# A change to a kernel

A Trainium2 kernel in raw Bass. Each change is traced through the code before it is run; then its result is given, and at the end why.

## The inputs

From the reference program:

~~~python
D_MODEL = 1024
BATCH = 1
SEQ = 256
DEPTH = 2
N_BRANCH = 4
HEAD_DIM = 64
BRANCH_WIDTH = D_MODEL // N_BRANCH
N_HEADS = BRANCH_WIDTH // HEAD_DIM
NORM_EPS = 1e-6
RW_DECAY_LORA = 64
RW_AAA_LORA = 64
RW_GATE_LORA = 128
RW_DECAY_SCALE = 0.606531
RW_LN_EPS = 64e-5
SB_BLOCK = 128
RET_CHUNK = 128
RET_GN_EPS = 1e-5
ROPE_BASE = 10000.0
CONV_WIDTH = 31
CONV_LN_EPS = 1e-5
D_FF = 2816
N_EXPERTS = 8
TOP_K = 2
D_FF_EXPERT = 1408
MOE_BLOCK = 256
RW_IN = 3 * BRANCH_WIDTH + RW_DECAY_LORA + RW_AAA_LORA + RW_GATE_LORA
SB_IN = 3 * BRANCH_WIDTH
RET_IN = 4 * BRANCH_WIDTH
CONV_IN = 2 * BRANCH_WIDTH
N_IN = RW_IN + SB_IN + RET_IN + CONV_IN
MIX_SPLITS = [RW_IN, RW_IN + SB_IN, RW_IN + SB_IN + RET_IN]
RW_SPLITS = [BRANCH_WIDTH, 2 * BRANCH_WIDTH, 3 * BRANCH_WIDTH,
             3 * BRANCH_WIDTH + RW_DECAY_LORA, 3 * BRANCH_WIDTH + RW_DECAY_LORA + RW_AAA_LORA]
RMS_EPS = 1e-6
ROPE_THETA = 500000.0
SSD_HEAD_DIM = 64
SSD_D_INNER = D_MODEL
SSD_GROUPS = 4
def setup_inputs(seed=0):
    out = dict(first_inputs(seed))
    for name, value in second_inputs(seed + 1).items():
        if name != "x":
            out[name + "_2"] = value
    return out
def setup_inputs(seed=0):
    import zlib
    import numpy as np
    out = dict(_drawn_inputs(seed))
    spreads = {}
    factors = {'rw_k_k': 3.319,
     'rw_ln_b': 8.0,
     'sb_q_norm': 2.706,
     'conv_b': 6.321,
     'conv_ln_b': 8.0,
     'even_conv_b_2': 6.727,
     'even_q_norm_2': 8.0,
     'even_k_norm_2': 8.0,
     'odd_norm_w_2': 6.285,
     'odd_q_norm_2': 8.0,
     'odd_k_norm_2': 8.0}
    for name, (base, spread) in spreads.items():
        noise = np.random.default_rng([zlib.crc32(name.encode()), seed]).standard_normal(out[name].shape)
        drawn = base * np.exp(spread * noise) if base else spread * noise
        out[name] = jnp.asarray(drawn.astype(out[name].dtype))
    for name, factor in factors.items():
        out[name] = (out[name] * factor).astype(out[name].dtype)
    return out
~~~

## The kernel

This version passes the check below. Parts that the changes do not touch are left out, as marked.

~~~python
import concourse.bass as bass
from concourse import mybir
from contextlib import ExitStack
from collections import namedtuple
import numpy as np
F = mybir.dt.float32
U32 = mybir.dt.uint32
I32 = mybir.dt.int32
R = mybir.dt.float32r
ALU = mybir.AluOpType
ACT = mybir.ActivationFunctionType
AX = mybir.AxisListType
T = 256
# ... lines 14 to 18 left out
RAW = 6
# ... lines 20 to 53 left out
    for key, half, width in (("pr", 32, 64), ("pp", 8, 16)):
# ... lines 55 to 70 left out
    put("cp", np.tile(c, (2, 1)))
    put("sp", np.tile(s, (2, 1)))
    put("cpe", np.tile(c[:, PLACE], (2, 1)))
    put("spe", np.tile(s[:, PLACE], (2, 1)))
# ... lines 75 to 127 left out
MUL, ADD, SUB, MAX, MIN = ALU.mult, ALU.add, ALU.subtract, ALU.max, ALU.min
# ... lines 129 to 131 left out
    for piece in loads(w)[0]:
# ... lines 133 to 143 left out
SETS = (2, 2, 2, 1, 1, 1, 1, 1)
DENSE = 2
GROUPS = ((2,), (3, 4), (5, 6), (7,))
CHUNKS = ((0, 512), (512, 512), (1024, 384))
HALVES = (slice(0, 64), slice(64, 128))
def loads(w):
    out, at = [], {}
    def piece(name, j, src):
        at[name, j] = len(out)
        out.append(Load(src, src.shape[0] // 128, src.shape[1], None, sum(z.turn is None for z in out)))
    def expert_piece(name, j, W, r0, r1, c0, c1, turn):
        at[name, j] = len(out)
        out.append(Load(W[:, r0:r1, c0:c1], (r1 - r0) // 128, c1 - c0, turn, sum(z.turn == turn for z in out)))
    def cols(name, W, c0, c1):
        for j, c in enumerate(range(c0, c1, 256)):
            piece(name, j, W[:, c:min(c + 256, c1)])
    def mix(l):
        W = w["w_in"][l]
# ... lines 162 to 172 left out
    def up(name, w1, w3, j, nt):
        for k, W in ((1, w1), (3, w3)):
            piece(f"{name}.{k}", j, W[:, 256 * j:min(256 * j + 256, 128 * nt)])
# ... lines 176 to 184 left out
    def expert_up(p, ch):
        c0, width = CHUNKS[ch]
# ... lines 187 to 190 left out
        for half in range(2):
# ... lines 192 to 203 left out
    W = w["even_w_in_2"][0]
    cols("exbc", W, 1024, 3072)
# ... lines 206 to 213 stand in the diff
    cols("oqk", W, 0, 2048)
    cols("ov", W, 2048, 3072)
    cols("og", W, 3072, 4096)
    for k in range(4):
        piece("oo.2", k, w["odd_w_out_2"][0][256 * k:256 * k + 256, :])
# ... lines 219 to 222 left out
    def up(self, engine, *name):
        self.count[engine] += 1
        if name:
            assert name not in self.table, name
            self.table[name] = engine, self.count[engine]
        return self.sems[engine], 1
    def on(self, *name):
        engine, value = ("PE", 1) if self.known is None else self.known[name]
        return self.sems[engine], value
    def now(self, engine):
        return self.sems[engine], self.count[engine]
class Rehearsal:
    def then_inc(self, sem, n):
        return self
    def wait_ge(self, sem, n):
        return self
# ... lines 239 to 242 left out
def build(nc, w, shapes, cst, par, xT, outT):
    ctx = ExitStack()
    with ctx:
# ... lines 246 to 264 left out
        LOADS, li = loads({k: np.broadcast_to(np.float32(0), n) for k, n in shapes.items()})
# ... lines 266 to 268 left out
        v_in = [sem(f"placed_values_landed{i}") for i in range(2)]
        warm, first_half, c0_in, par_in, c1_in, c2_in, lora_in, out_done, expert_half = (
            sem(k) for k in ("warm_zeros", "first_half_landed", "c0_landed", "par_landed", "c1_landed", "c2_landed", "lora_landed", "out_landed", "expert_half_landed"))
        sems = {"PE": sem("tensor_done"), "V": sem("vector_done"), "A": sem("scalar_done"), "G": sem("gpsimd_done")}
        counts = [Counts(sems)]
        def up(engine, *name):
            return counts[0].up(engine, *name)
        def on(*name):
            return counts[0].on(*name)
        def now(engine):
            return counts[0].now(engine)
# ... lines 280 to 296 left out
        def c(k, p=128, p0=0):
            g, o, n = where[k]
            return CT[g][p0:p0 + p, o:o + n]
        def pc(k, j=0, p0=0, p1=128):
            o, n = poff[k]
            return P_[p0:p1, o + j:o + j + 1]
# ... lines 303 to 308 left out
        ident = c("id")
# ... lines 310 to 317 left out
        def mm(e, out, l, r, start):
            return e.matmul(out, l, r, start=start, stop=True, skip_group_check=True)
# ... lines 320 to 328 left out
        def stt(e, out, a, s, b, o0, o1):
            return e.scalar_tensor_tensor(out=out, in0=a, scalar=s, in1=b, op0=o0, op1=o1)
        def ts(e, out, a, s1, s2, o0, o1=None):
            return e.tensor_scalar(out, a, s1, None, o0) if o1 is None else e.tensor_scalar(out, a, s1, s2, o0, o1)
        def tanh2(e, out, x, bias=0.0):
            return e.activation(out, x, ACT.Tanh, bias=bias, scale=0.5)
        def copy(e, out, x, scale=1.0):
            return e.activation(out, x, ACT.Copy, scale=scale)
# ... lines 337 to 343 left out
            e.tensor_tensor(a, a, x, MUL).then_inc(*up("V"))
# ... lines 345 to 349 left out
            e.tensor_tensor(a, a, x, MUL).then_inc(*up("V"))
# ... lines 351 to 354 left out
        def sums(e, cols_, tiles):
# ... lines 356 to 359 left out
        def spread(e, b, rs, js):
            for q, j in enumerate(js):
                for i in range(2):
                    for h in range(2):
                        last = mm(e, b[64 * h:64 * h + 64, T * q + 128 * i:T * q + 128 * i + 128],
                                  rs[:, i, j, h:h + 1].broadcast_to([128, 64]), ident, True)
            return last
# ... lines 367 to 395 left out
        def round_part(e, i, q):
            z, to = in_halves(i, q, (parts_of(i)[0], raw_of(i)))
            copy(e, to[0], to[1]).then_inc(*up("A", z % "hi", i))
        def pool_free(e):
            if now("G")[1]:
                e.wait_ge(*now("G"))
        odd_late = [li["og", 2], li["og", 3]] + [li["oo.2", j] for j in range(4)]
        even_late = [li["eg", 0], li["eg", 1]] + [li["eo.2", j] for j in range(6)]
        pool_pieces = {li["xd", (p, half, 2)] for p in range(8) for half in range(2)} | set([] + odd_late)
        def rest_piece(e, i, engine):
            if engine == "G":
                pool_free(e)
            for q in range(2 if i in HALVED else 1):
                rest_part(e, i, q, engine)
# ... lines 410 to 434 left out
        def token(e, i, blk, b):
            wv, n = wts(i), LOADS[i].n
            if blk == 0:
                e.wait_ge(*on("lo", i))
            for k in range(8):
                last = mm3(e, b[:, 0:n], cut(H, lambda z: z[:, k, 128 * blk:128 * blk + 128]), cut(wv, lambda z: z[:, k, :]), k == 0)
            last.then_inc(*(up("PE", "used", i) if blk else up("PE", "half", i)))
# ... lines 442 to 453 left out
            e.tensor_tensor(SQ[:, 0:2, :], SQ[:, 0:2, :], SQ[:, 2 * j:2 * j + 2, :], ADD).then_inc(*up("V", "joined", n, j))
# ... lines 455 to 477 left out
        def begin_pe(e, n, pieces, between=None):
# ... lines 479 to 534 left out
            e.tensor_tensor(H[1][:, k:k + 2, :], tmp[:, k:k + 2, :], H[0][:, k:k + 2, :].bitcast(F), SUB).then_inc(*up("V", "H lo", n, k))
# ... lines 536 to 551 left out
        ar = Arena(0)
# ... lines 553 to 555 left out
        own = ar.at
# ... lines 557 to 566 left out
        Gm, Ym, AR = rw(2, 4, 256), rw(2, 4, 64), rw(2, 4, 2, 64)
# ... lines 568 to 604 left out
        def bulk_pe(e, l):
            def one(name, j, u):
# ... lines 607 to 611 left out
                column_tile(e, p, bank_of(u), H, 1).then_inc(*up("PE", "used", p))
# ... lines 613 to 728 left out
                e.tensor_tensor(BP[i][1], BV[i], BP[i][0].bitcast(F), SUB).then_inc(*up("V", "branch lo", l, i))
# ... lines 730 to 759 left out
                e.tensor_tensor(Mo, Mo, v, ADD).then_inc(*up("V", "merged", l, n))
# ... lines 761 to 798 left out
        def stick_dve(e, l):
# ... lines 800 to 816 left out
            for h in range(4):
                u, w_ = s_u[h % 2], s_w[h % 2]
# ... lines 819 to 830 left out
        def stick_act(e, l):
# ... lines 832 to 836 left out
            for h in range(4):
                u, w_ = s_u[h % 2], s_w[h % 2]
# ... lines 839 to 916 left out
            e.tensor_tensor(d, y, y, MUL).then_inc(*up("V", "heads squares", *key))
# ... lines 918 to 925 left out
            e.tensor_tensor(y, y, two(b), MUL).then_inc(*up("V"))
# ... lines 927 to 934 left out
            e.tensor_tensor(c_up[:, :, 30:286], acc, d, MUL).then_inc(*up("V"))
# ... lines 936 to 940 left out
                    e.wait_ge(sems["V"], now("V")[1] - 1)
# ... lines 942 to 948 left out
            e.tensor_tensor(d, acc, acc, MUL).then_inc(*up("V", "conv squares", l))
# ... lines 950 to 957 left out
            e.tensor_tensor(acc, acc, b[:, 0:T].unsqueeze(1).broadcast_to([128, 2, T]), MUL).then_inc(*up("V"))
# ... lines 959 to 974 left out
                e.tensor_tensor(s_, r_tm, r_t2, ADD).then_inc(*up("V", "rotated", l, i))
# ... lines 976 to 982 left out
                e.tensor_tensor(u[:, 0:256], b2[:, 0:256], dk, MUL).then_inc(*up("V"))
                e.tensor_tensor(u[:, 256:384], b2[:, 256:384], dk[:, 0:128], MUL).then_inc(*up("V", "ret masked", l, h))
# ... lines 985 to 1020 left out
        def rwkv_pe(e, l):
# ... lines 1022 to 1098 left out
            for q in range(4):
                o, j = 64 * (q % 2), q // 2
                hs = slice(o, o + 64)
                W, U = rtmp[hs, 0, :], rtmp[hs, 1, :]
# ... lines 1103 to 1135 left out
        def rwkv_act(e, l):
# ... lines 1137 to 1176 left out
            for q in range(4):
                hs = HALVES[q % 2]
                W, U = rtmp[hs, 0, :], rtmp[hs, 1, :]
# ... lines 1180 to 1192 left out
        def rwkv_dve(e, l):
# ... lines 1194 to 1199 left out
            e.tensor_tensor(rd[:, 6:8, :], pz[:, 6:8, 0:T], pz[:, 6:8, 1:T + 1], SUB).then_inc(*up("V"))
# ... lines 1201 to 1206 left out
            e.tensor_tensor(rd[:, 0:6, :], pz[:, 0:6, 0:T], pz[:, 0:6, 1:T + 1], SUB).then_inc(*up("V"))
# ... lines 1208 to 1226 left out
            e.tensor_tensor(rtmp, kk, kk, MUL).then_inc(*up("V", "kk squares", l))
            e.wait_ge(*on("Pi", l))
            e.tensor_tensor(cum, cum, sig, SUB).then_inc(*up("V", "decay before", l))
# ... lines 1230 to 1239 left out
            e.tensor_tensor(k, k, rtmp, MUL).then_inc(*up("V"))
# ... lines 1241 to 1243 left out
            e.tensor_tensor(kk, kk, two(b6), MUL).then_inc(*up("V"))
            e.wait_ge(*now("V"))
            e.tensor_tensor(be, kk, aa, MUL).then_inc(*up("V"))
            e.wait_ge(*now("V"))
            e.tensor_tensor(be, be, Pi, MUL).then_inc(*up("V", "beta", l))
            e.tensor_tensor(ka, k, Pi, MUL).then_inc(*up("V", "kappa", l))
# ... lines 1250 to 1254 left out
                e.tensor_tensor(AR[:, i, :, 0, :], ch(kk)[:, i], ch(Pm)[:, i], MUL).then_inc(*up("V"))
                e.tensor_tensor(AR[:, i, :, 1, :], ch(r)[:, i], ch(Pp)[:, i], MUL).then_inc(*up("V", "AR", l, i))
            yield
            e.wait_ge(*on("bonus sums", l))
            e.tensor_tensor(bon, two(b7), v, MUL).then_inc(*up("V", "bon", l))
# ... lines 1260 to 1272 left out
                    e.tensor_copy(Ym8[HALVES[q]], eye).then_inc(*up("V"))
                    e.tensor_copy(Xm[HALVES[q]], eye).then_inc(*(up("V", "eye", l) if q else up("V")))
# ... lines 1275 to 1281 left out
                    e.tensor_tensor(Am, m3(Gm)[:, :, 0:64], msk, MUL).then_inc(*up("V", "level mask", l, lv + 1))
                e.wait_ge(*on("X product", l, lv))
                e.tensor_tensor(Xm, Xm, eight(bx), SUB).then_inc(*up("V"))
                e.wait_ge(*on("Y product", l, lv))
                e.tensor_tensor(Ym8, Ym8, eight(by), SUB).then_inc(*up("V", "Y", l, lv))
                yield
            for q in range(4):
                hs = HALVES[q % 2]
                W = rtmp[hs, 0, :]
# ... lines 1291 to 1293 left out
                    e.tensor_tensor(W, W, b6[hs, 0:256], SUB).then_inc(*up("V", "W", l, q))
# ... lines 1295 to 1300 left out
                        e.tensor_tensor(St, St, ps, ADD).then_inc(*up("V"))
# ... lines 1302 to 1312 left out
            e.tensor_tensor(cum, cum, bon, ADD).then_inc(*up("V"))
            e.wait_ge(*now("V"))
            e.tensor_tensor(cum, cum, gg, MUL).then_inc(*up("V", "branch", l, 0))
# ... lines 1316 to 1325 left out
            e.tensor_tensor(Am, m3(Gm)[:, :, 0:64], msk, MUL).then_inc(*up("G", "level mask", l, 0))
# ... lines 1327 to 1495 left out
        def down_pe(e, name, part, j, nt, first, banks=B[4:8]):
# ... lines 1497 to 1560 left out
            e.tensor_tensor(hid[1][:, 2 * j:2 * j + m, :], v, hid[0][:, 2 * j:2 * j + m, :].bitcast(F), SUB).then_inc(*up("V", "hid lo", name, j))
        def add_X(e, n, j, value, ready):
            e.wait_ge(*ready)
            e.tensor_tensor(X[:, 2 * j:2 * j + 2, :], X[:, 2 * j:2 * j + 2, :], value, ADD).then_inc(*up("V", "added", n, j))
# ... lines 1565 to 1623 left out
        GROUP_OF = {p: g for g, ps in enumerate(GROUPS) for p in ps}
# ... lines 1625 to 1723 left out
            e.tensor_copy(m_lg, B[5][:, 0:16].rearrange("p (i e) -> p i e", i=2)).then_inc(*up("V"))
# ... lines 1725 to 1731 left out
            e.tensor_copy(m_fx, m_idx).then_inc(*up("V"))
# ... lines 1733 to 1737 left out
            e.tensor_tensor(m_sel, m_s1, m_s2, ADD).then_inc(*up("V", "selected"))
# ... lines 1739 to 1741 left out
            e.tensor_tensor(m_gs[:, :, 0:1], m_mx[:, :, 1:2], m_mx[:, :, 0:1], SUB).then_inc(*up("V"))
            e.wait_ge(*now("V"))
            e.tensor_tensor(m_gs[:, :, 0:1], m_gs[:, :, 0:1], rt2[1][:, 0:2].unsqueeze(2), MUL).then_inc(*up("V", "logit gap"))
# ... lines 1745 to 1753 left out
            e.tensor_copy(m_who, m_int.bitcast(U32)).then_inc(*up("V"))
            e.wait_ge(*on("ranks"))
            e.tensor_tensor(m_v, B[5][:, 16:32].rearrange("p (i e) -> p i e", i=2), m_sel, MUL).then_inc(*up("V"))
# ... lines 1757 to 1784 left out
        def places_dve(e, g):
# ... lines 1786 to 1789 left out
            for blk in range(2):
                for n, p in enumerate(GROUPS[g]):
                    w_ = 128 * SETS[p]
# ... lines 1793 to 1854 left out
        def turn_hidden_dve(e, p, ch, s, b):
            m = CHUNKS[ch][1] // 128
            e.wait_ge(*on("hid hi", p, ch, s))
            if (p, s) in PACKED:
                part = m_hid[s][0][:, 4 * ch:4 * ch + m, :]
# ... lines 1860 to 1877 left out
        def expert_up_pe(e, p, ch, k, h):
            i = li["xu", (p, ch, k, h)]
            wv, width, g = wts(i), CHUNKS[ch][1], GROUP_OF[p]
# ... lines 1881 to 2039 left out
        def moe_act(e):
# ... lines 2041 to 2045 left out
            for p in range(9):
                jobs = turn_jobs(p)
                for i in range(STEPS):
                    piece = turn_piece(p, i)
                    if piece is not None:
# ... lines 2051 to 2058 left out
                        elif piece[0] == "xu":
                            _, ch, k, h = piece[1]
                            for s in range(SETS[p] if h else 0):
                                t, width = unit[p, ch, s], CHUNKS[ch][1]
# ... lines 2063 to 2100 left out
        def packed_dve(e, p, ch, k, s):
            t, width = unit[p, ch, s], CHUNKS[ch][1]
# ... lines 2103 to 2117 left out
        def moe_dve(e):
# ... lines 2119 to 2123 left out
            for p in range(9):
# ... lines 2125 to 2127 left out
                for i in range(STEPS):
                    piece = turn_piece(p, i)
                    if piece is not None:
# ... lines 2131 to 2137 left out
                        elif piece[0] == "xu":
                            _, ch, k, h = piece[1]
                            for s in range(SETS[p] if h else 0):
                                t, width = unit[p, ch, s], CHUNKS[ch][1]
# ... lines 2142 to 2178 left out
        def qk_evac(e, i, u, b, raw, sq, f0, placed):
            rounds(e, i)
            e.wait_ge(*on("used", i))
            for q in range(2):
# ... lines 2183 to 2185 left out
                copy(e, dst, src).then_inc(*(up("A", "raw", i) if q else up("A")))
            if u >= 2:
                e.wait_ge(*on("head sums", i - 2))
            e.wait_ge(*on("raw", i))
            e.activation(sq[u % 2], raw[:, f0:f0 + 2, :], ACT.Square).then_inc(*up("A", "out", i))
        def qk_sums(e, i, n, f0, sq):
# ... lines 2192 to 2195 left out
            last.then_inc(*up("PE", "head sums", i))
        def qk_factors(e, i, n, name):
            r, x, a = (z[:, 0:4 * n] for z in (rt_[1], rt_[0], rt_[2]))
            e.wait_ge(*on("head sums", i))
            ts(e, x, B[7][:, 0:4 * n], 1.0 / 64, EPS, MUL, ADD).then_inc(*up("V"))
# ... lines 2201 to 2204 left out
            ts(e, rv_[:, :, 0:n // 2, :], rv_[:, :, 0:n // 2, :], -0.125, None, MUL).then_inc(*up("V", "factors", name))
        def turn_pe(e, name, tiles, banks2, tmps, n):
# ... lines 2207 to 2258 stand in the diff
                    case = cases[t]
                    for a in case.after:
                        e.wait_ge(*on(*a))
                    if t >= 3:
                        e.wait_ge(*on("attended", name, t - 3))
                    if t >= 2:
                        e.wait_ge(*on("weights by key", name, t - 2, 1))
                    for at, n, qs, keys, _, _ in case.parts:
                        for hh in range(2):
                            last = mm(e, case.banks[hh][:, at:at + n], qs(hh), keys(hh), True)
                    last.then_inc(*up("PE", "scores", name, t))
# ... lines 2270 to 2289 stand in the diff
                    last.then_inc(*up("PE", "values", name, t - 2))
                yield
        def attend_dve(e, name, cases, z):
            for t in range(len(cases) + 2):
                if t < len(cases):
                    case, m = cases[t], z.m[t % 2]
                    e.wait_ge(*on("scores", name, t))
                    for hh in range(2):
                        v = z.v[t % 2][hh]
                        if t >= 2:
                            e.wait_ge(*on("weights turned", name, t - 2, hh))
                        for at, n, _, _, f_, mask in case.parts:
                            stt(e, v[:, at:at + n], case.banks[hh][:, at:at + n], f_(hh), mask, MUL, ADD).then_inc(*up("V"))
                        e.wait_ge(*now("V"))
                        for k, (at, n) in enumerate(case.sums):
                            last = e.tensor_reduce(m[:, 0, hh, k:k + 1], v[:, at:at + n], AX.X, MIN)
# ... lines 2306 to 2317 stand in the diff
                if t < len(cases):
                    m = z.m[t % 2]
                    for hh in range(2):
                        e.wait_ge(*on("weights", name, t, hh))
                        e.reciprocal(m[:, 2, hh, :], m[:, 1, hh, :]).then_inc(*up("V", "one over sum", name, t, hh))
                    yield
        def last_rest(e, name, cases):
# ... lines 2325 to 2330 left out
        def attend_act(e, name, cases, z):
            for t in range(len(cases) + 2):
                if t < len(cases):
                    case, m = cases[t], z.m[t % 2]
                    for hh in range(2):
                        v = z.v[t % 2][hh]
                        e.wait_ge(*on("top", name, t, hh))
                        for k, (at, n) in enumerate(case.sums):
                            last = exp(e, v[:, at:at + n], v[:, at:at + n], scale=-1.0, bias=m[:, 0, hh, k:k + 1], accum_out=m[:, 1, hh, k:k + 1])
                            last.then_inc(*(up("A", "weights", name, t, hh) if k == len(case.sums) - 1 else up("A")))
                if 1 <= t <= len(cases):
                    n = 128 * len(cases[t - 1].blocks)
                    if t >= 3:
                        e.wait_ge(*on("values", name, t - 3))
                    for hh in range(2):
                        e.wait_ge(*on("weights turned", name, t - 1, hh))
# ... lines 2347 to 2359 stand in the diff
                    copy(e, hi, whole).then_inc(*up("A", "hid hi", name, j))
                yield
        def out_pe(e, name, part, nt, banks):
            for j in range(nt // 2):
                down_pe(e, name, part, j, nt, j == 0, banks)
# ... lines 2365 to 2386 left out
        e_tmps = [tuple(ea(T) for _ in range(3)) for _ in range(2)]
        gt_at = ea.at
        e_gt = ea(2, T)
        e_vn = [ea(2, T), e_gt]
# ... lines 2391 to 2400 left out
        e_tiles = []
        for hp in range(4):
            e_tiles += [(4 * g + hp, "eqn", False) for g in range(3)] + [(12 + 4 * g + hp, "ekn", True) for g in range(3)]
        e_tmps = [e_tmps[s % 2] for s in range(len(e_tiles))]
# ... lines 2405 to 2407 left out
        def even_case(hp, i):
            own = slice(128 * i, 128 * i + 128)
            def part(g, at, n, ks, mask):
                return (at, n, lambda hh: e_raw[HALVES[hh], 4 * g + hp, own], lambda hh: e_raw[HALVES[hh], 12 + 4 * g + hp, ks],
                        lambda hh: e_rs[:, i, 4 * g + hp, hh:hh + 1], mask)
            def val(g, blk):
                return lambda hh: e_v[:, blk, 64 * (8 * g + 2 * hp + hh):64 * (8 * g + 2 * hp + hh) + 64]
            placed = lambda z: z[:, hp, :].rearrange("p (m a) -> p a m", a=4)[:, 2 * i:2 * i + 2, :]
            after = [("turned", "even", 6 * hp + 5)]
            u = 2 * hp + i
# ... lines 2418 to 2424 stand in the diff
                         part(2, 384, 128, own, dm[:, 640:768])],
                        [(0, 512)], [0] * 4, [(val(0, 0), 0, 128, 0), (val(0, 1), 128, 128, 0), (val(1, i), 256, 128, 0), (val(2, i), 384, 128, 0)],
# ... lines 2427 to 2430 left out
        def y_act(e):
            for j in range(4):
# ... lines 2433 to 2438 stand in the diff
            for j in range(4):
                e.wait_ge(*on("hid hi", "eo", j))
# ... lines 2441 to 2464 stand in the diff
                column_tile(e, p, b, H, 0)
                yield
                column_tile(e, p, b, H, 1).then_inc(*up("PE", "used", p))
                if name == "eqk" and j:
                    qk_sums(e, p - 1, 24, 2 * j - 2, e_sq[(j - 1) % 2])
                yield
# ... lines 2471 to 2485 stand in the diff
                    rounds(e, p)
                yield
                if name == "eqk":
                    qk_evac(e, p, j, b, e_raw, e_sq, 2 * j, True)
                else:
                    silu_act(e, p, b, e_gt2)
# ... lines 2492 to 2498 stand in the diff
            rests(e, p)
# ... lines 2500 to 2509 stand in the diff
                yield
                if name == "eqk":
                    rests(e, p)
                    yield
                    if j == 11:
                        qk_factors(e, p, 24, "even")
# ... lines 2516 to 2518 left out
        def ssd_pe(e):
            def group_sums(g):
# ... lines 2521 to 2524 left out
                last.then_inc(*up("PE", "ssd sums", g))
# ... lines 2526 to 2530 left out
            last.then_inc(*up("PE", "dt turned"))
# ... lines 2532 to 2623 left out
        def ssd_dve(e):
# ... lines 2625 to 2637 left out
            for h in range(17):
                g = h // 4
                if h < 16:
                    u, b = e_u[h % 2], B[(1, 0)[h % 2]]
                    if h % 4 == 0:
                        if h:
                            e.wait_ge(*on("ssd weights", h - 1))
# ... lines 2645 to 2650 left out
                    ts(e, u[:, 0:256], b[:, 0:256], tokd[:, 1, 0, h:h + 1], 0.0, SUB, MIN).then_inc(*up("V"))
                    ts(e, u[:, 256:384], b[:, 128:256], tokd[:, 1, 1, h:h + 1], 0.0, SUB, MIN).then_inc(*up("V", "decay gap", h))
                    e.wait_ge(*on("decay", h))
                    e.wait_ge(*on("CB masked", g))
                    e.tensor_tensor(u, u, cbm, MUL).then_inc(*up("V", "ssd weights", h))
                if h >= 2 and h % 2 == 0:
                    f = h // 2 - 1
                    e.wait_ge(*on("ssd product", h - 1))
                    stt(e, xbc[:, f, :], xbc[:, f, :], pc("eds", f), B[2][:, 0:T], MUL, ADD).then_inc(*up("V", "ssd out", f))
# ... lines 2660 to 2664 left out
            e.wait_ge(*on("ssd sums", 3))
            ts(e, x, B[3][:, 0:8], 1.0 / 256, EPS, MUL, ADD).then_inc(*up("V"))
# ... lines 2667 to 2669 left out
            e.wait_ge(*on("ssd wide"))
            for f in range(8):
# ... lines 2672 to 2681 stand in the diff
            for u in range(3, 13):
                name, j = CONV[u]
# ... lines 2684 to 2694 left out
        def even_act(e):
# ... lines 2696 to 2700 left out
            for u in range(14):
                if u < 13:
# ... lines 2703 to 2706 left out
                    e.wait_ge(*on("used", p))
# ... lines 2708 to 2737 left out
        def even_dve(e):
# ... lines 2739 to 2752 left out
            for u in range(13):
# ... lines 2754 to 2775 left out
                else:
                    e.wait_ge(*on("silu", p))
                    stt(e, zs[:, 2 * j:2 * j + 2, :], e_gt, 1.0, two(B[u % 8]), ADD, MUL).then_inc(*up("V", "out", p))
                    if j == 0:
                        ts(e, dtT, dtT, pc("edt", 0, 0, 16), None, ADD).then_inc(*up("V", "dt biased"))
                    if j == 2:
                        step_sizes_dve(e)
            e.wait_ge(c2_in, 16)
            e.tensor_copy(one_hot, ident[0:16, 0:16]).then_inc(*up("V"))
# ... lines 2785 to 2799 left out
        def even_pool(e):
            e.wait_ge(*on(*x_done(4, 3)))
            for z in e_pad:
# ... lines 2803 to 2810 stand in the diff
        o_sq = [o_oT[:, 0:2, :], o_oT[:, 2:4, :]]
        o_tmps = [tuple(oa(T) for _ in range(3)) for _ in range(2)]
# ... lines 2813 to 2817 left out
        o_tiles = []
        for hp in range(8):
            o_tiles += [(hp, "oqn", False), (8 + hp, "okn", True)]
        o_tmps = [o_tmps[s % 2] for s in range(len(o_tiles))]
        def odd_case(hp):
            ca = c("ca")
            def part(i, at, mask):
# ... lines 2825 to 2829 left out
            after = [("turned", "odd", 2 * hp + 1)]
            if hp == 2:
                after.append(("out", li["ov", 3], 0))
            return Case(after, ((B[0], B[2], B[4])[hp % 3], (B[1], B[3])[hp % 2]),
                        [part(0, 0, ca[:, 128:256]), part(1, 128, ca)], [(0, 128), (128, 256)], [0, 1, 1],
                        [(val(0), 0, 256, 0), (val(1), 256, 128, 128)], o_oT[:, hp, :], o_g[:, hp, :],
                        (hp // 2, o_oThi[:, f2, :], (o_oT[:, f2, :], o_oTlo[:, f2, :])) if hp % 2 else None)
# ... lines 2837 to 2843 stand in the diff
        def odd_free(u):
            name, j = ODDP[u - 1 if ODDP[u][0] == "og" else u - 4 if u in (4, 5) else u - 2]
            return ("out", li[name, j], 1 if ODDP[u][0] == "og" else u % 2) if name == "ov" else ("out", li[name, j])
        def oddp_pe(e):
            for u, (name, j) in enumerate(ODDP[3:], 3):
# ... lines 2849 to 2860 left out
                else:
# ... lines 2862 to 2864 left out
                    column_tile(e, p, b, H, 1).then_inc(*up("PE", "used", p))
# ... lines 2866 to 2913 left out
        def odd_act(e):
# ... lines 2915 to 2920 left out
            for j in range(3):
                e.wait_ge(*on("raw", li["oqk", j]))
                if j == 2:
                    e.wait_ge(*on("head sums", li["oqk", 0]))
                e.activation(o_sq[j % 2], o_raw[:, 2 * j:2 * j + 2, :], ACT.Square).then_inc(*up("A", "out", li["oqk", j]))
            walk(ODD, reciprocals=True, bulk=oddp_act(e), A=attend_act(e, "oo", o_cases, o_z), O=out_act(e, "oo", 8))
        def odd_dve(e):
# ... lines 2928 to 2932 left out
            for j in range(3):
                widened(e, 5, li["oqk", j], o_raw[:, 2 * j:2 * j + 2, :], B[4 + j]).then_inc(*up("V", "raw", li["oqk", j]))
            walk(ODD, reciprocals=True, bulk=oddp_dve(e), Q=turn_dve(e, "odd", o_tiles, (B[6], B[7]), o_tmps, o_raw),
                 A=attend_dve(e, "oo", o_cases, o_z), L=last_rest(e, "oo", o_cases), O=out_dve(e, "oo", 8))
# ... lines 2937 to 2944 stand in the diff
            ffn_pe(e)
            mix_pe(e, 1)
# ... lines 2947 to 2967 left out
            even_pool(e)
            odd_pool(e)
# ... lines 2970 to 2980 stand in the diff
            for j in (2, 3):
                e.dma_start(X[:, 2 * j:2 * j + 2, :], x_quarter(j)).then_inc(x_in[j], 16)
            e.dma_start(raw_of(0)[:, 1024:2048], fixed_w[0][:, 1024:2048]).then_inc(landed[0], 16)
            who = {}
            for i, piece in enumerate(LOADS):
                if i == 0:
                    continue
                if piece.turn is not None and piece.turn not in who:
                    e.wait_ge(*on("experts known"))
                    who[piece.turn] = e.value_load(m_int[0:1, piece.turn:piece.turn + 1], min_val=0, max_val=7)
                if i == 2:
# ... lines 2992 to 2997 stand in the diff
                    if i - RAW == li[f"rw{l}", 0]:
                        e.wait_ge(*on("lora pad", l))
# ... lines 3000 to 3008 stand in the diff
                else:
                    src = expert_w[bass.ds(who[piece.turn], 1), piece.place].rearrange("x p n -> p (x n)")
                if i == FIRST:
                    e.dma_start(raw[:, 0:1024], src[:, 0:1024]).then_inc(expert_half, 16)
                    e.dma_start(raw[:, 1024:2048], src[:, 1024:2048]).then_inc(landed[i % RAW], 16)
                    continue
                e.dma_start(raw, src[:, 0:piece.kt * piece.n]).then_inc(landed[i % RAW], 16)
# ... lines 3016 to 3047 left out
~~~

## The check

Each version is built for the chip and then run in the instruction-level simulator with its race detector on. The run must end, and the outputs must be finite and agree with the reference within bounds. A version can fail by a data race, a semaphore race, a deadlock, NaN or inf, wrong values, a read of memory that it has not written, or a refusal by the build. The simulator fills memory that was never written with NaN and refuses most reads of bytes that still belong to an earlier tile.

## Change 1, to the kernel above

~~~diff
--- before.py
+++ after.py
@@ -206,8 +206,12 @@
     cols("edt", W, 3072, 3200)
     cols("ez", W, 0, 1024)
     cols("eqk", W, 3088, 6160)
-    cols("ev", W, 6160, 7696)
-    cols("eg", W, 7696, 8208)
+    for j in (0, 2, 4):
+        piece("ev", j, W[:, 6160 + 256 * j:6416 + 256 * j])
+    piece("eg", 0, W[:, 7696:7952])
+    for j in (1, 3, 5):
+        piece("ev", j, W[:, 6160 + 256 * j:6416 + 256 * j])
+    piece("eg", 1, W[:, 7952:8208])
     for k in range(6):
         piece("eo.2", k, w["even_w_out_2"][0][256 * k:256 * k + 256, :])
     W = w["odd_w_in_2"][0]
@@ -2207,52 +2211,42 @@
             r = factor_view(rt_, n)
             e.wait_ge(*on("factors", name))
             for s in range(len(tiles) + 1):
+                b = banks2[s % 2]
+                if s >= 3:
+                    e.wait_ge(*on("turned", name, s - 3))
                 if s:
                     e.wait_ge(*on("unturned", name, s - 1))
+                    mm(e, b[:, T:2 * T], c("pp"), tmps[s - 1][2], True).then_inc(*up("PE", "turn", name, s - 1))
                 if s < len(tiles) and tiles[s][2]:
-                    spread(e, banks2[0], r, [tiles[s][0]]).then_inc(*up("PE", "key factors", name, s))
-                if s:
-                    if s >= 2:
-                        e.wait_ge(*on("sin part", name, s - 2))
-                    mm(e, banks2[1][:, 0:T], c("pp"), tmps[s - 1][2], True).then_inc(*up("PE", "turn", name, s - 1))
+                    spread(e, b, r, [tiles[s][0]]).then_inc(*up("PE", "key factors", name, s))
                 yield
         def turn_dve(e, name, tiles, banks2, tmps, raw):
+            cos, sin = {"even": (c("cpe"), c("spe")), "odd": (c("cp"), c("sp"))}[name]
             for s in range(len(tiles) + 1):
                 if s < len(tiles):
                     j, key, is_k = tiles[s]
-                    un = tmps[s][2]
+                    own, un, across = tmps[s]
                     if s >= 2:
-                        e.wait_ge(*on("turn", name, s - 2))
-                        e.wait_ge(*on("cos part", name, s - 2))
+                        e.wait_ge(*on("turned", name, s - 2))
                     if is_k:
                         e.wait_ge(*on("key factors", name, s))
-                        stt(e, un, raw[:, j, :], pc(key), banks2[0][:, 0:T], MUL, MUL).then_inc(*up("V", "unturned", name, s))
+                        stt(e, un, raw[:, j, :], pc(key), banks2[s % 2][:, 0:T], MUL, MUL).then_inc(*up("V"))
+                        e.wait_ge(*now("V"))
+                        e.tensor_tensor(across, un, sin, MUL).then_inc(*up("V", "unturned", name, s))
+                        e.tensor_tensor(own, un, cos, MUL).then_inc(*up("V", "own part", name, s))
                     else:
-                        ts(e, un, raw[:, j, :], pc(key), None, MUL).then_inc(*up("V", "unturned", name, s))
+                        stt(e, across, raw[:, j, :], pc(key), sin, MUL, MUL).then_inc(*up("V", "unturned", name, s))
+                        stt(e, own, raw[:, j, :], pc(key), cos, MUL, MUL).then_inc(*up("V", "own part", name, s))
                 if s:
-                    tmp, tm2, un = tmps[s - 1]
                     e.wait_ge(*on("turn", name, s - 1))
-                    e.tensor_tensor(tm2, banks2[1][:, 0:T], c({"even": "spe", "odd": "sp"}[name]), MUL).then_inc(*up("V", "sin part", name, s - 1))
-                    e.wait_ge(*on("cos part", name, s - 1))
-                    e.wait_ge(*now("V"))
-                    e.tensor_tensor(raw[:, tiles[s - 1][0], :], tmp, tm2, ADD).then_inc(*up("V", "turned", name, s - 1))
-                yield
-        def turn_pool(e, name, tiles, tmps, pieces={}):
-            for s in range(len(tiles) + 1):
-                if s:
-                    tmp, tm2, un = tmps[s - 1]
-                    if s >= 3:
-                        e.wait_ge(*on("turned", name, s - 3))
-                    e.wait_ge(*on("unturned", name, s - 1))
-                    pool_free(e)
-                    e.tensor_tensor(tmp, un, c({"even": "cpe", "odd": "cp"}[name]), MUL).then_inc(*up("G", "cos part", name, s - 1))
-                if s in pieces:
-                    rest_piece(e, pieces[s], "G")
+                    e.wait_ge(*on("own part", name, s - 1))
+                    e.tensor_tensor(raw[:, tiles[s - 1][0], :], banks2[s % 2][:, T:2 * T], tmps[s - 1][0], ADD).then_inc(*up("V", "turned", name, s - 1))
+                yield
         Case = namedtuple("Case", "after banks parts sums blocks vals out gate part")
-        Buffers = namedtuple("Buffers", "v t d m")
+        Buffers = namedtuple("Buffers", "v t m")
         def attend_buffers(ar, n, groups):
             return Buffers([[ar(n) for _ in range(2)] for _ in range(2)], [[ar(n) for _ in range(2)] for _ in range(2)],
-                           [[[ar(128) for _ in range(groups)] for _ in range(2)] for _ in range(2)], [ar(3, 2, groups) for _ in range(2)])
+                           [ar(3, 2, groups) for _ in range(2)])
         def attend_pe(e, name, cases, z):
             for t in range(len(cases) + 2):
                 if t < len(cases):
@@ -2270,20 +2264,24 @@
                 if 1 <= t <= len(cases):
                     case = cases[t - 1]
                     for hh in range(2):
-                        e.wait_ge(*on("diagonal", name, t - 1, hh))
-                        for j, k in enumerate(case.blocks):
-                            last = mm(e, case.banks[hh][:, 128 * j:128 * j + 128], z.v[(t - 1) % 2][hh][:, 128 * j:128 * j + 128],
-                                      z.d[(t - 1) % 2][hh][k], True)
+                        e.wait_ge(*on("weights", name, t - 1, hh))
+                        for j in range(len(case.blocks)):
+                            last = e.transpose(case.banks[hh][:, 128 * j:128 * j + 128], z.v[(t - 1) % 2][hh][:, 128 * j:128 * j + 128], ident)
                         last.then_inc(*up("PE", "weights turned", name, t - 1, hh))
                 if t >= 2:
                     case = cases[t - 2]
-                    if name == "eo" and t == 2:
-                        for z_ in v_in:
-                            e.wait_ge(z_, 16 * 8 * 3)
+                    if name == "eo" and t in (2, 6):
+                        for k, z_ in enumerate(v_in):
+                            e.wait_ge(z_, 16 * 8 * (3 if t == 6 else 2 - k))
                     if name == "oo" and t == 2:
                         e.wait_ge(*on("out", li["ov", 3], 1))
                     for hh in range(2):
                         e.wait_ge(*on("weights by key", name, t - 2, hh))
+                        e.wait_ge(*on("one over sum", name, t - 2, hh))
+                    for k in range(len(case.sums)):
+                        for hh in range(2):
+                            mm(e, case.banks[0][HALVES[hh], 256 + 128 * k:384 + 128 * k],
+                               z.m[t % 2][:, 2, hh, k:k + 1].broadcast_to([128, 64]), ident, True)
                     for n, (val, at, w_, to) in enumerate(case.vals):
                         for hh in range(2):
                             last = mm(e, case.banks[0][HALVES[hh], to:to + w_], val(hh), z.t[t % 2][hh][:, at:at + w_], n == 0)
@@ -2306,12 +2304,15 @@
                             last.then_inc(*(up("V", "top", name, t, hh) if k == len(case.sums) - 1 else up("V")))
                 if t >= 2:
                     case = cases[t - 2]
-                    o = case.banks[0][:, 0:max(to + w_ for _, _, w_, to in case.vals)]
+                    width = 128 * len(case.sums)
+                    o, over = case.banks[0][:, 0:width], case.banks[0][:, 256:256 + width]
+                    if case.gate.shape != o.shape:
+                        o, over = (z_.rearrange("p (a m) -> p a m", a=2) for z_ in (o, over))
+                    e.wait_ge(*on("out", li["og", (t - 2) // 2] if name == "oo" else li["eg", (t - 2) // 4]))
                     e.wait_ge(*on("values", name, t - 2))
-                    if case.gate.shape != o.shape:
-                        o = o.rearrange("p (a m) -> p a m", a=2)
-                    e.wait_ge(*on("out", li["og", (t - 2) // 2] if name == "oo" else li["eg", (t - 2) // 4]))
-                    stt(e, case.out, o, 0.5, case.gate, MUL, MUL).then_inc(*up("V", "attended", name, t - 2))
+                    stt(e, case.gate, over, 0.5, case.gate, MUL, MUL).then_inc(*up("V"))
+                    e.wait_ge(*now("V"))
+                    e.tensor_tensor(case.out, o, case.gate, MUL).then_inc(*up("V", "attended", name, t - 2))
                 if t >= 3 and cases[t - 3].part is not None:
                     attend_rest(e, name, cases[t - 3])
                 yield
@@ -2347,13 +2348,6 @@
                         copy(e, z.t[(t - 1) % 2][hh][:, 0:n], cases[t - 1].banks[hh][:, 0:n]).then_inc(*up("A", "weights by key", name, t - 1, hh))
                 if t < len(cases):
                     yield
-                    for hh in range(2):
-                        e.wait_ge(*on("one over sum", name, t, hh))
-                        if t >= 2:
-                            e.wait_ge(*on("weights turned", name, t - 2, hh))
-                        for k in range(len(cases[t].sums)):
-                            last = copy(e, z.d[t % 2][hh][k], ident, scale=z.m[t % 2][:, 2, hh, k:k + 1])
-                            last.then_inc(*(up("A", "diagonal", name, t, hh) if k == len(cases[t].sums) - 1 else up("A")))
                 if t >= 2 and cases[t - 2].part is not None:
                     j, hi, (whole, _) = cases[t - 2].part
                     e.wait_ge(*on("attended", name, t - 2))
@@ -2418,7 +2412,7 @@
             if u == 0:
                 after.append(("y normed", 7))
             if u in (1, 2):
-                after.append(("out", li["ev", 3 + u], 2 - u))
+                after.append(("out", li["ev", 2 * u], 2 - u))
             f2 = slice(hp - 1, hp + 1)
             return Case(after, ((B[0], B[2], B[5])[u % 3], (B[1], B[4])[u % 2]),
                         [part(0, 0, 256, slice(0, 256), dm[:, 256 * i:256 * i + 256]), part(1, 256, 128, own, dm[:, 512:640]),
@@ -2433,6 +2427,9 @@
                 if j == 0:
                     e.wait_ge(*on("turned", "even", 23))
                     e.wait_ge(*on("y normed", 7))
+                if j == 3:
+                    for z_ in v_in:
+                        e.wait_ge(z_, 16 * 8 * 3)
                 copy(e, y_hi[:, 2 * j:2 * j + 2, :], xbc[:, 2 * j:2 * j + 2, :]).then_inc(*up("A", "hid hi", "eo", j))
                 yield
         def y_dve(e):
@@ -2441,24 +2438,24 @@
                 e.tensor_tensor(y_lo[:, 2 * j:2 * j + 2, :], xbc[:, 2 * j:2 * j + 2, :], y_hi[:, 2 * j:2 * j + 2, :].bitcast(F), SUB).then_inc(
                     *up("V", "hid lo", "eo", j))
                 yield
-        DIL = [("eqk", j) for j in range(12)] + [("ev", j) for j in range(6) for _ in range(2)] + [("eg", j) for j in range(2)]
+        V_ORDER = (0, 2, 4, 1, 3, 5)
+        DIL = ([("eqk", j, 0) for j in range(12)] + [("ev", j, i) for j in V_ORDER[:3] for i in range(2)] + [("eg", 0, 0)]
+               + [("ev", j, i) for j in V_ORDER[3:] for i in range(2)] + [("eg", 1, 0)])
         CONV = [("exbc", j) for j in range(8)] + [("edt", 0)] + [("ez", j) for j in range(4)]
-        LATE = 24
+        LATE = 18
         def dil_bank(u):
             return B[6] if u >= LATE else B[4 + u % 3]
         def dil_free(u):
             v = max(v for v in range(u) if dil_bank(v) is dil_bank(u))
-            name, j = DIL[v]
-            if name == "ev":
-                return ("out", li[name, j], v % 2)
-            return ("out", li[name, j])
+            name, j, i = DIL[v]
+            return ("out", li[name, j], i) if name == "ev" else ("out", li[name, j])
         def dil_pe(e):
-            for u, (name, j) in enumerate(DIL):
+            for u, (name, j, i) in enumerate(DIL):
                 p, b = li[name, j], dil_bank(u)
                 if u >= 3:
                     e.wait_ge(*on(*dil_free(u)))
                 if name == "ev":
-                    token(e, p, u % 2, b)
+                    token(e, p, i, b)
                     yield
                     continue
                 e.wait_ge(*on("lo", p))
@@ -2471,15 +2468,16 @@
                 if name == "eqk" and j == 11:
                     qk_sums(e, p, 24, 22, e_sq[1])
         def dil_act(e):
-            for u, (name, j) in enumerate(DIL):
+            for u, (name, j, i) in enumerate(DIL):
                 p, b = li[name, j], dil_bank(u)
                 if name == "ev":
-                    if u % 2 == 0:
+                    n = V_ORDER.index(j)
+                    if i == 0:
                         rounds(e, p)
-                    e.wait_ge(*on("half" if u % 2 == 0 else "used", p))
-                    if j >= 2 and u % 2 == 0:
-                        e.wait_ge(v_in[j % 2], 16 * 8 * (j // 2))
-                    copy(e, e_vn[j % 2][:, u % 2, :], b[:, 0:256]).then_inc(*up("A", "out", p, u % 2))
+                    e.wait_ge(*on("used" if i else "half", p))
+                    if n >= 2 and i == 0:
+                        e.wait_ge(v_in[n % 2], 16 * 8 * (n // 2))
+                    copy(e, e_vn[n % 2][:, i, :], b[:, 0:256]).then_inc(*up("A", "out", p, i))
                     yield
                     continue
                 if name == "eg":
@@ -2492,7 +2490,9 @@
                 yield
         def silu_act(e, p, b, tmp):
             e.wait_ge(*on("used", p))
-            if p - 1 in (li["eg", 0], li["og", 0], li["og", 1], li["og", 2]):
+            if p == li["eg", 1]:
+                e.wait_ge(*on("out", li["eg", 0]))
+            if p - 1 in (li["og", 0], li["og", 1], li["og", 2]):
                 e.wait_ge(*on("out", p - 1))
             tanh2(e, tmp, two(b)).then_inc(*up("A", "silu", p))
         def silu_dve(e, p, b, tmp, dst):
@@ -2500,10 +2500,10 @@
             e.wait_ge(*on("silu", p))
             stt(e, dst, tmp, 1.0, two(b), ADD, MUL).then_inc(*up("V", "out", p))
         def dil_dve(e):
-            for u, (name, j) in enumerate(DIL):
+            for u, (name, j, i) in enumerate(DIL):
                 p, b = li[name, j], dil_bank(u)
                 if name == "ev":
-                    if u % 2:
+                    if i:
                         rests(e, p)
                     yield
                     continue
@@ -2672,10 +2672,11 @@
                 g = f // 2
                 stt(e, y[:, f, :], y[:, f, :], pc("esn", f), B[1 + g // 2][:, T * (g % 2):T * (g % 2) + T], MUL, MUL).then_inc(*up("V", "y normed", f))
             yield
-        EVEN = "." + ".D" * 25 + "Q" + ".Q" * 12 + "AQR.AQR." + "AQRQ" * 2 + "AQRQQ" * 2 + "ARYARYOYAOYALOOOO"
+        EVEN = "." + ".D" * 25 + "Q" + ".QQ" * 3 + "." + "AQR.Q.QAQR.Q.QAQR.QQ" + "AQR.Q.QAQR.QQAQR.Q.Q" + "ARYARYOYAOYALOOOO"
         assert EVEN.count(".") == 40
         def even_out_pe(e):
             e.wait_ge(*on("attended", "eo", 5))
+            e.wait_ge(*on("out", li["eg", 1]))
             yield from out_pe(e, "eo", even_part, 12, e_out)
         def even_pe(e):
             begin_pe(e, 4, [(li["exbc", j], B[j]) for j in range(3)], lambda: last_scatters_pe(e))
@@ -2803,8 +2804,6 @@
                 pool_free(e)
                 last = e.memset(z[:, :, 0:3], 0.0)
                 last.then_inc(*(up("G", "tap pads") if z is e_pad[1] else up("G")))
-            e.wait_ge(c2_in, 16)
-            turn_pool(e, "even", e_tiles, e_tmps)
         oa = Arena(0)
         o_raw = oa(16, T)
         o_v, o_g, (o_oT, o_oTlo) = oa(2, 1024), oa(8, T), in_place(oa, 8, T)
@@ -2837,7 +2836,7 @@
         o_cases = [odd_case(hp) for hp in range(8)]
         odd_part = lambda k: (o_oThi[:, k, :], o_oTlo[:, k, :])
         ODDP = [("oqk", j) for j in range(8)] + [("ov", j) for j in range(4) for _ in range(2)] + [("og", j) for j in range(4)]
-        ODD = "." * 10 + ".QQ.Q.QQ.AR.QQ.AR...." + "AQRQ." * 5 + "AR." + "AOALOOO"
+        ODD = "." * 10 + ".Q.Q.QAR.Q.QAR.Q.QQ.Q.QQ.Q" + "AR.Q" * 5 + "AR." + "AOALOOO"
         assert ODD.count(".") == 26
         def odd_bank(u):
             return B[5] if ODDP[u][0] == "og" else B[6] if u == 2 else B[1] if u == 3 else B[4 + u % 2]
@@ -2937,8 +2936,7 @@
             for j in range(4):
                 add_X(e, 6, j, two(B[4 + j]), filled("oo", j))
         def odd_pool(e):
-            turn_pool(e, "odd", o_tiles, o_tmps, {9: odd_late[0], 11: odd_late[1], 15: odd_late[2]})
-            for p in odd_late[3:]:
+            for p in odd_late:
                 rest_piece(e, p, "G")
         def tensor_program(e):
             mix_pe(e, 0)
@@ -2970,11 +2968,12 @@
         def x_quarter(j):
             return xT[:, 2 * j:2 * j + 2, :]
         def place_values(e, j):
+            n = V_ORDER.index(j)
             e.wait_ge(*on("out", li["ev", j], 1))
             for a in range(4):
                 for h in range(2):
                     p0 = 64 * (a % 2) + 32 * h
-                    e.dma_start(e_v[p0:p0 + 32, a // 2, 256 * j:256 * j + 256], e_vn[j % 2][a:128:4, h, :]).then_inc(v_in[j % 2], 16)
+                    e.dma_start(e_v[p0:p0 + 32, a // 2, 256 * j:256 * j + 256], e_vn[n % 2][a:128:4, h, :]).then_inc(v_in[n % 2], 16)
         def sync_program(e):
             e.dma_start(P_[:, :], par).then_inc(par_in, 16)
             e.dma_start(raw_of(0)[:, 0:1024], fixed_w[0][:, 0:1024]).then_inc(first_half, 16)
@@ -2992,6 +2991,9 @@
                     e.dma_start(CT["c0"][:, :], cst["c0"]).then_inc(c0_in, 16)
                 if i == 4:
                     e.dma_start(CT["c1"][:, :], cst["c1"]).then_inc(c1_in, 16)
+                for j in V_ORDER:
+                    if i - RAW - 1 == li["ev", j]:
+                        place_values(e, j)
                 if i >= RAW:
                     e.wait_ge(*on("used", i - RAW))
                 for l in range(2):
@@ -3000,9 +3002,6 @@
                         e.dma_start(lw[0:64, :], w["rw_w2"][l]).then_inc(lora_in, 16)
                         e.dma_start(lam[64:128, :], w["rw_a2"][l]).then_inc(lora_in, 16)
                         e.dma_start(lg, w["rw_g2"][l]).then_inc(lora_in, 16)
-                j = i - RAW - li["ev", 0] - 1
-                if 0 <= j < 6:
-                    place_values(e, j)
                 raw = raw_of(i)
                 if piece.turn is None:
                     src = fixed_w[piece.place]
~~~

### Trace

1. Hunks in order.
 - `loads`: piece order becomes ev0, ev2, ev4, eg0, ev1, ev3, ev5, eg1.
 - `turn_pe`/`turn_dve`: banks alternate by `s % 2`, factors in `0:T`, product in `T:2T`; sine is applied before `pp`; `turn_pool` goes.
 - `Buffers`: field `d` goes.
 - `attend_pe`: transposes replace the diagonal products; two v_in waits; reciprocals are broadcast into columns 256 up of `banks[0]`.
 - `attend_dve`: the gate is scaled in place.
 - `attend_act`: the diagonals go.
 - `even_case`: bank-release names. `y_act`: v_in wait at j=3.
 - `DIL`, `LATE`, `dil_*`, `silu_act`: new order.
 - `EVEN`, `ODD` strings, `even_out_pe`, pools.
 - `place_values` and its place in the sync loop.

2. Load order against use. With ev0 at E: ev2 E+1, ev4 E+2, eg0 E+3, ev1 E+4, ev3 E+5, ev5 E+6, eg1 E+7. `DIL` walks the same order, so `rounds(e, p)` and `rests(e, p)` meet pieces in ascending index, once each. The old `even_late` is not in `pool_pieces` (`set([] + odd_late)`), so the printed lines attach nothing to it.

3. Dilated banks. u=12..17 use B4, B5, B6, B4, B5, B6; u≥18 uses B6. At u=18 `dil_free` gives v=17, `("out", ev4, 1)`; at u=19 it gives `("out", eg0)`. Case 1 takes B4, last held by u=15, ev2 half 1: `li["ev", 2 * u], 2 - u` gives (ev2, 1). Case 2 takes B5, last held by u=16: (ev4, 0). Both names match.

4. Walk counts. `EVEN` dots: 1+25+3+1+5+5 = 40; PE yields 24+6+2+6+2 = 40. Q: 1+6+18 = 25 for 24 tiles. Case 0 needs `turned 5`, hence 7 Q steps: 7 precede it. Case 2 needs 13: 7+3+3. Case 4 needs 19 and case 6 needs 25, both met exactly. A: 10, R: 8. `ODD` dots: 10+3+2+5+5+1 = 26; Q: 3+2+7+5 = 17. A0 needs 3, A1 needs 5, A7 needs 17: present. Gates: even t=2 needs eg0 (chunk 32) with 34 dots behind it; odd t=4 needs og1 (chunk 22) with 22. No engine meets a wait whose producer comes later in the string.

5. Turn hand-off. PE at s writes b with `T:2T`, then perhaps `spread` into `0:T`. Could DVE read b while PE writes it, a bank collision? For a key tile DVE first waits `key factors`, which follows the product on PE, and matmuls complete in program order; only then does it read either half. For a query tile PE writes nothing after the product. Two steps later PE waits `turned s-3`, the last DVE read of that bank. Step 2 has no such wait, but step 0 wrote nothing there, since tile 0 is a query in both lists. The factors' own read of B7 precedes `factors`.

6. Turn temporaries. `own`, `un`, `across` recycle every two tiles; `turned s-2` follows the PE product that read `across` and the add that read `own`. `un` is read after `e.wait_ge(*now("V"))`. The add into `raw` waits `own part`, whose increment comes after the other reads of that tile. The removed waits `cos part` guarded Pool's accesses, which no longer exist; `sin part` guarded DVE's PSUM read of the product, which is now in the add and is covered by the alternating banks and `turned s-3`.

7. Rotation arithmetic. Is `pp`(x·sin) equal to (`pp` x)·sin? Yes if paired rows carry equal sines and the sign sits in `pp`. The lines that fill `pp` and the tables are left out, so the printed text does not settle this. `np.tile(s, (2, 1))` and `s[:, PLACE]` act on heads and positions, neither breaking pairs. This stays a residual risk for wrong values.

8. Constants. `turn_pool` took with it a `c2_in` wait. DVE now reads `cpe`; `even_dve` contains `e.wait_ge(c2_in, 16)` before `one_hot`, and DVE read `spe` already. The group holding `cp` is not printed.

9. Transposes. PE waits `weights` for its hh (ACT's exp, fully counted), then transposes fp32 128×128 blocks into bank columns 128j. The Trainium skill says transposes write the input dtype to PSUM, and each is a whole result, so clearing bits over the bank harms no neighbour's data. ACT copies after `weights turned`.

10. Reciprocal broadcast. lhsT `[128,64]` of 1/sum against `ident` gives 1/sum[n] on 64 rows, the same form as `spread`. It overwrites columns 256:384 (even) or 256:512 (odd) after both `weights by key` waits, so ACT has finished reading. Does its start flag spoil the value sums? All broadcasts precede the values; values at n=0 start afresh, clearing bits, not data, so columns 256 up survive. Odd n=1 adds into 128:256, written by n=0's 0:256. Odd k=0,1 match query blocks 0,1.

11. `m` slots. The reciprocal of t+2 overwrites `m[:, 2]` that PE reads for t. DVE waits `values t` in its A part before that R, and the increment sits on a later matmul than the broadcasts. The slot is free.

12. Gate. `stt` has one PSUM input, `over`, and one SBUF input; then `now("V")`; then one PSUM input `o`. Even width 128 is reshaped to two by 64 like the gate; odd is 256. Each case owns its own gate slice, so scaling in place is met once. `attended` guards reuse of the bank by t+3, after both reads.

13. Value placement. Cases 0–3 need column pieces 0, 2, 4. n = 0, 1, 2 go to v_in[0], [1], [0]: at t=2 the waits are 256 and 128. Could a later batch help meet 256? Batch three (ev3) is issued after `out ev3`, whose copy waited v_in[0] ≥ 256. For v_in[1] ≥ 128, ev1's copy waited 128 first. At t=6 both wait 384. No borrowed count exists.

14. Sync order. ev4 is placed at i=E+9, after loads needing at most `used` E+2; ev5 at E+13, after `used` E+6. ACT's n=5 waits v_in[1] ≥ 256, from ev1 at E+11, which needs `used` up to E+4. No cycle.

15. Reuse by `y_hi`. The old full v_in wait at t=2 shielded later writes. ACT at A7 waits `values 4`, behind PE's full v_in wait, so Y1–Y3 are covered, and j=3 waits explicitly. Y0 runs after A6, without that cover. With `e_tmps` taking six T and `e_gt` two after it, the first six T would be turn temporaries, which `turned 23` frees; the line placing `y_hi` is left out.

16. `e_gt2` and the pool. eg1's silu waits `out eg0`, now named by piece. `odd_pool` runs its late pieces in ascending order; `rest_part` and its waits are left out. `even_out_pe` gains a harmless wait. The arena shift from dropping `d` cannot be placed from the printed lines.

17. Weighing. No fault follows from a printed line. The riskiest new access is the broadcast into the bank still holding turned weights; `e.wait_ge(*on("weights by key", name, t - 2, hh))` closes it. Unseen sign placement and arena overlays remain. The forecast is that the version should pass.

Verdict before the run: it passes the check (chance of passing: 82 in 100).

### Result

The version passed the check. It also gave the right result on a Trainium2 chip.

## Why change 1 passed

A near version failed with a data race:

~~~text
PsumBankConflict: PSUM bank conflict (core 0): DVE READ(b7) and the earlier PE WRITE(b7) both use PSUM bank 7, partitions 0-31, and nothing orders them: the earlier instruction is PE instruction #11174 and engine DVE is only synchronized with PE instructions through #11173.
Prior Instruction I-12345 :  PE Matmult wait:S[vector_done]>=1478 out=[dt.float32@b7_set+256:[[512, 128], [1, 256]]] in=[dt.float32@s_arena_set+22721:[[24072, 128], [1, 256]], dt.float32@s_c1_set:[[3328, 128], [1, 128]]] start_tensor_calc=True stop_tensor_calc=True tile_size=(128, 128) tile_position=(0, 0)  update:S[tensor_done]++1
[cut]
~~~

From that version to this one (the hunks that bear on the fault; one other is left out):

~~~diff
--- before.py
+++ after.py
@@ -2212,13 +2212,12 @@
             e.wait_ge(*on("factors", name))
             for s in range(len(tiles) + 1):
+                b = banks2[s % 2]
+                if s >= 3:
+                    e.wait_ge(*on("turned", name, s - 3))
                 if s:
                     e.wait_ge(*on("unturned", name, s - 1))
+                    mm(e, b[:, T:2 * T], c("pp"), tmps[s - 1][2], True).then_inc(*up("PE", "turn", name, s - 1))
                 if s < len(tiles) and tiles[s][2]:
-                    spread(e, banks2[0], r, [tiles[s][0]]).then_inc(*up("PE", "key factors", name, s))
-                if s:
-                    if s >= 3:
-                        e.wait_ge(*on("turned", name, s - 3))
-                    at = T * ((s - 1) % 2)
-                    mm(e, banks2[1][:, at:at + T], c("pp"), tmps[s - 1][2], True).then_inc(*up("PE", "turn", name, s - 1))
+                    spread(e, b, r, [tiles[s][0]]).then_inc(*up("PE", "key factors", name, s))
                 yield
         def turn_dve(e, name, tiles, banks2, tmps, raw):
@@ -2232,5 +2231,5 @@
                     if is_k:
                         e.wait_ge(*on("key factors", name, s))
-                        stt(e, un, raw[:, j, :], pc(key), banks2[0][:, 0:T], MUL, MUL).then_inc(*up("V"))
+                        stt(e, un, raw[:, j, :], pc(key), banks2[s % 2][:, 0:T], MUL, MUL).then_inc(*up("V"))
                         e.wait_ge(*now("V"))
                         e.tensor_tensor(across, un, sin, MUL).then_inc(*up("V", "unturned", name, s))
@@ -2242,6 +2241,5 @@
                     e.wait_ge(*on("turn", name, s - 1))
                     e.wait_ge(*on("own part", name, s - 1))
-                    at = T * ((s - 1) % 2)
-                    e.tensor_tensor(raw[:, tiles[s - 1][0], :], banks2[1][:, at:at + T], tmps[s - 1][0], ADD).then_inc(*up("V", "turned", name, s - 1))
+                    e.tensor_tensor(raw[:, tiles[s - 1][0], :], banks2[s % 2][:, T:2 * T], tmps[s - 1][0], ADD).then_inc(*up("V", "turned", name, s - 1))
                 yield
         Case = namedtuple("Case", "after banks parts sums blocks vals out gate part")
~~~

The easiest place to break is the overlap of the next product with the add of the tile before. At step s-1, `turn_dve` signals `unturned` for tile s-1 before it adds tile s-2. PE can therefore issue product s-1 while that add is still reading PSUM.

The passing version keeps them apart with `b = banks2[s % 2]`. Product s-1 goes to `banks2[s % 2]`, while the add of s-2 reads `banks2[(s - 1) % 2]`. Before a bank is used again, PE waits `on("turned", name, s - 3)`, the add that last read it. Where PE writes `spread` after the product, DVE waits `key factors` first.

The near version put every product in `banks2[1]` and alternated halves with `at = T * ((s - 1) % 2)`. Its wait on `turned` s-3 freed only the half. The message names a PE write at `b7_set+256` and a DVE read of b7 that nothing orders. The reader is likely the add of s-2 in columns 0:256, since `at` is 256 for an odd tile.

The deciding rule is stated by the message, and the Trainium skill's PSUM page agrees: two engines may not use one bank and quadrant at once, even at disjoint columns. The kernel before the change used one bank too, but PE waited `sin part` s-2 there.

The trace in hindsight. The forecast was right. Step 5 decided it: it asked about a collision within one bank and closed it with `turned s-3` and `key factors`. It did not spell out that the add of s-2 lies in the other bank, and step 17 ranked the reciprocal broadcast as riskier. The recounts hold: 40 and 26 dots, 25 and 17 Q steps, waits of 256, 128 and 384, and placements at E+9, E+11 and E+13. Step 7 (rotation tables), step 15 (where `y_hi` lies) and step 16 (arena shift, `rest_part`) rested on left-out lines; the passes in the simulator and on the chip settle these doubts for this version.

To carry over. When a change double-buffers PE output that VectorE reads, check that the two buffers lie in different PSUM banks or quadrants, or that a wait orders the read before the next write; separate column halves of one bank and quadrant are not enough.
